# Two-layer modulated transformer with spatial gating, attention and gated feed-forward

A Trainium2 kernel in Tile, and a series of changes to it. Each change is traced through the code, then its result is given.

The kernel runs a spatially gated MLP, a convolutional feed-forward, an attention block and a second feed-forward over latent and context tokens. Most large matmuls split their operands into a rounded `hi` and a remainder `lo` in float32r and add three products in PSUM, where `psA` has two slots of two banks and `psB` four slots of one bank. Python generators, advanced by `step` and `tick`, interleave modulation columns, weight loads, normalisation and the flips into `xT` with the main matmul loops. Intermediate rows, flipped activations and attention outputs pass through DRAM tiles such as `xs`, `xT` and `oscr`. Tracked tile accesses order the engines and the DMAs, and slots of a tag are taken in the order of first writes.

## The inputs

The reference program's inputs, by name, type and shape:

~~~text
x: float32 [1, 1024, 1024]
c: float32 [1, 1024]
ctx: float32 [1, 256, 1024]
c_ctx: float32 [1024]
ada_w: float32 [2, 1024, 6144]
ada_b: float32 [2, 6144]
norm_g: float32 [2, 4, 1024]
a_w_in: float32 [1, 1024, 4096]
a_ln_g: float32 [1, 2048]
a_ln_b: float32 [1, 2048]
a_w_s: float32 [1, 8, 128, 128]
a_b_s: float32 [1, 8, 128]
a_w_out: float32 [1, 2048, 1024]
b_w_qkv: float32 [1, 1024, 1536]
b_b_qkv: float32 [1, 1536]
b_sink: float32 [1, 16]
b_w_o: float32 [1, 1024, 1024]
f_w_up: float32 [2, 1024, 5632]
f_conv_w: float32 [2, 3, 2816]
f_conv_b: float32 [2, 2816]
f_w_down: float32 [2, 2816, 1024]
~~~

## The kernel

This version passes the check below. Parts that the changes do not touch are left out, as marked.

~~~python
from contextlib import ExitStack
import numpy as np
import concourse.bass as bass
import concourse.tile as tile
from concourse import mybir
from concourse.masks import make_identity
from concourse._compat import with_exitstack
F32 = mybir.dt.float32
F32R = mybir.dt.float32r
AF = mybir.ActivationFunctionType
ALU = mybir.AluOpType
P = 128
D = 1024
KD = D // P
SEQ = 1024
CTX = 256
E = 2048
FFN = 2816
NF = FFN // P
EPS = 1e-6
BIG = 1.0e30
HD = 64
NH = 16
NKV = 4
FB = 4
# ... lines 26 to 31 left out
):
# ... lines 33 to 35 left out
        def __init__(self, eng, name):
            self.eng, self.name = eng, name
        def __getattr__(self, op):
            fn = getattr(self.eng, op)
            def call(*a, **kw):
                ins = fn(*a, **kw)
                if self.name in pins:
                    tc.keep_in_program_order(ins)
                return ins
            return call
    V, S, G, T = Engine(nc.vector, "V"), Engine(nc.scalar, "S"), Engine(nc.gpsimd, "G"), Engine(nc.tensor, "T")
    Q = Engine(nc.sync, "Q")
    const = ctx.enter_context(tc.tile_pool(name="const", bufs=1))
    sb = ctx.enter_context(tc.tile_pool(name="sb", bufs=1))
    ps = ctx.enter_context(tc.tile_pool(name="ps", bufs=1, space=bass.MemoryType.PSUM))
    dr = ctx.enter_context(tc.tile_pool(name="dr", bufs=1, space=bass.MemoryType.DRAM))
    uid = [0]
    def nm(s):
        uid[0] += 1
        return f"{s}_{uid[0]}"
    def t_raw():
        return sb.tile([P, 1024], F32, name=nm("raw"), tag="raw", bufs=3)
    def t_row(dt=F32, shape=(P, 1024)):
        return sb.tile(list(shape), dt, name=nm("row"), tag="row", bufs=7)
    def t_tmp(shape=(P, 648), dt=F32):
        return sb.tile(list(shape), dt, name=nm("tmp"), tag="tmp", bufs=8)
    def t_big(shape, dt=F32R):
        return sb.tile(list(shape), dt, name=nm("big"), tag="big", bufs=8)
    def t_act(shape=(P, 2, 644), dt=F32R):
        return sb.tile(list(shape), dt, name=nm("act"), tag="act", bufs=6)
    def t_y(shape=(P, 5, 1024), dt=F32):
        return sb.tile(list(shape), dt, name=nm("y"), tag="y", bufs=1)
    def t_acc():
        return sb.tile([P, 1024], F32, name=nm("acc"), tag="acc", bufs=2)
    def t_gate():
        return sb.tile([P, 1024], F32, name=nm("gate"), tag="gate", bufs=2)
    def t_sm(w=2):
        return sb.tile([P, w], F32, name=nm("sm"), tag="sm", bufs=24)
    def t_w(tag, dt=F32R, shape=(P, 1024)):
        return sb.tile(list(shape), dt, name=nm(tag), tag=tag, bufs=4)
    def psA(shape=(P, 2, 512)):
        return ps.tile(list(shape), F32, name=nm("psA"), tag="psA", bufs=2)
    def psB(shape=(P, 512)):
        return ps.tile(list(shape), F32, name=nm("psB"), tag="psB", bufs=4)
    def wsplit(dview, a):
        raw = t_raw()
        Q.dma_start(raw.rearrange("p (a b) -> p a b", a=a), dview)
        hi, lo = t_w("wh"), t_w("wl")
        S.copy(hi, raw)
        V.tensor_sub(lo, raw, hi)
        return hi.rearrange("p (a b) -> p a b", a=a), lo.rearrange("p (a b) -> p a b", a=a)
    def w_cols(w, col):
        return wsplit(w[:, col:col + P].rearrange("(k p) n -> p k n", p=P), KD)
    def w_rows(w, row, col):
        return wsplit(w[row:row + 2 * P, col:col + 512].rearrange("(k p) n -> p k n", p=P), 2)
    def mm3(p, wh, wl, xh, xl, first, last):
        T.matmul(p, wh, xh, start=first, stop=False)
        T.matmul(p, wh, xl, start=False, stop=False)
        T.matmul(p, wl, xh, start=False, stop=last)
    vec = lambda v: v.rearrange("(k p) -> k p", p=P)
    def load_rows(dviews):
        R = sum(v.shape[0] for v in dviews)
        rows = t_tmp((P, P))
        o = 0
        for v in dviews:
            Q.dma_start(rows[o:o + v.shape[0], :], v)
            o += v.shape[0]
        return rows, R
    def cols_of(rows, R, name, wide=False):
        p = psA((P, P)) if wide else psB((P, P))
        T.transpose(out=p[:, :R], in_=rows[:R, :], identity=ident[:R, :R])
        cols = const.tile([P, R], F32, name=name)
        V.tensor_copy(cols, p[:, :R])
        return cols
    ident = const.tile([P, P], F32, name="ident")
    make_identity(nc, ident)
    ones = const.tile([P, P], F32, name="ones")
    G.memset(ones, 1.0)
    mhalf = const.tile([P, 1], F32, name="mhalf")
    G.memset(mhalf, -0.5)
    mone = const.tile([P, 2], F32, name="mone")
    G.memset(mone, -1.0)
    rstT = const.tile([P, 96], F32, name="rstT")
    modc = const.tile([P, 8, 2, 8], F32, name="modc")
    crows, cR = load_rows([vec(c_in[0]), vec(cctx_in)])
    S.activation(crows[:cR, :], crows[:cR, :], AF.Silu)
    ccols = cols_of(crows, cR, "ccols")
    slots = {}
    def mod_cols(l, m, s):
        if (l, m) not in slots:
            slots[(l, m)] = len(slots)
        return modc[:, slots[(l, m)], s, :]
    def finish_cols(l, m, s, p, ks):
        dst = mod_cols(l, m, s)[:, ks]
        V.tensor_tensor(out=dst, in0=p, in1=abcols[:, 48 * l + 8 * m:48 * l + 8 * m + 8][:, ks], op=ALU.add)
        if m in (1, 4):
            o = 32 * l + (0 if m == 1 else 16)
            V.scalar_tensor_tensor(out=dst, in0=dst, scalar=1.0, in1=ngcols[:, o:o + 8][:, ks],
                                   op0=ALU.add, op1=ALU.mult)
    def ada_steps(l, m, streams):
        accs = [t_acc() for _ in streams]
        for k in range(KD):
            raw = t_raw()
            Q.dma_start(raw, ada_w[l, k * P:(k + 1) * P, m * D:(m + 1) * D])
            for s, acc in zip(streams, accs):
                cc = ccols[:, 8 * s + k:8 * s + k + 1]
                if k == 0:
                    V.tensor_scalar(out=acc, in0=raw, scalar1=cc, scalar2=None, op0=ALU.mult)
                else:
                    V.scalar_tensor_tensor(out=acc, in0=raw, scalar=cc, in1=acc, op0=ALU.mult, op1=ALU.add)
            yield
        if m in (2, 5):
            bb, ng = t_row(), t_row()
            Q.dma_start(bb, ada_b[l, m * D:(m + 1) * D].partition_broadcast(P))
            Q.dma_start(ng, norm_g[l, 1 if m == 2 else 3].partition_broadcast(P))
            for s, acc in zip(streams, accs):
                g = t_gate()
                for h in range(2):
                    hs = slice(h * 512, (h + 1) * 512)
                    p = psB()
                    T.matmul(p, ones, acc[:, hs], start=True, stop=True)
                    V.tensor_tensor(out=g[:, hs], in0=p, in1=bb[:, hs], op=ALU.add)
                V.tensor_tensor(out=g, in0=g, in1=ng, op=ALU.mult)
                gates[(l, m, s)] = g
        else:
            for s, acc in zip(streams, accs):
                p = psB()
                for k in range(KD):
                    T.matmul(p[:, k:k + 1], acc[:, k * P:(k + 1) * P], ones[:, 0:1], start=True, stop=True)
                finish_cols(l, m, s, p[:, 0:KD], slice(0, KD))
        yield
    gates = {}
    def chain(*gens):
        for g in gens:
            yield from g
    def step(gen, n=1):
        for _ in range(n):
            next(gen, None)
    xs = [None] + [dr.tile([10 * P, D], F32, name=f"xs{i}") for i in range(1, 4)]
    xT = [dr.tile([P, KD, 10 * P], F32, name=f"xT{i}") for i in range(4)]
    vscr = [dr.tile([5 * P, E], F32, name=f"vscr{i}") for i in range(2)]
    qscr = dr.tile([SEQ, 2 * D], F32, name="qscr")
    qraw = dr.tile([3, P, 512], F32, name="qraw")
    oscr = dr.tile([P, KD, 2, SEQ], F32, name="oscr")
    woscr = dr.tile([2, KD, P, 2, 512], F32, name="woscr")
    def src_row(stage, t):
        if stage == 0:
            return x_in[0, t * P:(t + 1) * P, :] if t < 8 else ctx_in[0, (t - 8) * P:(t - 7) * P, :]
        return xs[stage][t * P:(t + 1) * P, :]
    nrst = [0]
    def rstd_of(src):
        junk = t_tmp((P, 1024), mybir.dt.bfloat16)
        r = rstT[:, nrst[0]:nrst[0] + 1]
        nrst[0] += 1
        ss = t_sm(1)
        S.activation(junk, src, AF.Square, accum_out=ss)
        G.tensor_scalar(out=ss, in0=ss, scalar1=1.0 / D, scalar2=EPS, op0=ALU.mult, op1=ALU.add)
        G.tensor_tensor(out=r, in0=ss, in1=mhalf, op=ALU.pow)
        return r
    def normed(src, dst):
        r = rstd_of(src)
        G.tensor_scalar(out=dst, in0=src, scalar1=r, scalar2=0.0, op0=ALU.mult, op1=ALU.add)
    def flip(stage, t, xn, wide=False):
        xt = t_row(shape=(P, KD, P))
        pw = psA((P, KD, P)) if wide else None
        pq = [pw[:, 4 * q:4 * q + 4, :] if wide else psB((P, 4, P)) for q in range(2)]
        for k in range(KD):
            T.transpose(out=pq[k // 4][:, k % 4, :], in_=xn[:, k * P:(k + 1) * P], identity=ident)
        for q in range(2):
            S.copy(xt[:, 4 * q:4 * q + 4, :], pq[q])
        S.dma_start(xT[stage][:, :, t * P:(t + 1) * P], xt)
        return xt
    def hk(hb, z, k):
        if (z, k // 2) not in hb:
            hb[z, k // 2] = t_big((P, 2, 648))
        return hb[z, k // 2][:, k % 2, :]
    def build(hb, stage, l, mi, segs, zeros, W):
        tms = {}
        def load(k):
            tms[k] = t_tmp()
            for a, b in zeros:
                G.memset(tms[k][:, a:b], 0.0)
            for col, tok, n in segs:
                Q.dma_start(tms[k][:, col:col + n], xT[stage][:, k, tok:tok + n])
        load(0)
        load(1)
        yield
        for k in range(KD):
            if k + 2 < KD:
                load(k + 2)
            tm = tms.pop(k)
            for col, tok, n in segs:
                s = 0 if tok < SEQ else 1
                V.tensor_scalar(out=tm[:, col:col + n], in0=tm[:, col:col + n],
                                scalar1=mod_cols(l, mi + 1, s)[:, k:k + 1], scalar2=mod_cols(l, mi, s)[:, k:k + 1],
                                op0=ALU.mult, op1=ALU.add)
            S.copy(hk(hb, 0, k)[:, 0:W], tm[:, 0:W])
            V.tensor_sub(hk(hb, 1, k)[:, 0:W], tm[:, 0:W], hk(hb, 0, k)[:, 0:W])
            yield
    def halo(hb, xt, l, mi, c, col):
        tm = t_sm(KD)
        V.tensor_tensor(out=tm, in0=xt[:, :, c], in1=mod_cols(l, mi + 1, 0), op=ALU.mult)
        V.tensor_tensor(out=tm, in0=tm, in1=mod_cols(l, mi, 0), op=ALU.add)
        for q in range(KD // 2):
            V.tensor_copy(hb[0, q][:, :, col], tm[:, 2 * q:2 * q + 2])
            V.tensor_sub(hb[1, q][:, :, col], tm[:, 2 * q:2 * q + 2], hb[0, q][:, :, col])
    def up_cols(p, w, hb, c0, hw, halves=(0, 1)):
        wh, wl = w
        for k in range(KD):
            for i, (a, z) in enumerate(((wh, 0), (wh, 1), (wl, 0))):
                b = hk(hb, z, k)
                for h in halves:
                    T.matmul(p[:, h, :hw], a[:, k, :], b[:, c0 + h * hw:c0 + (h + 1) * hw],
                             start=(k == 0 and i == 0), stop=(k == KD - 1 and i == 2))
    def wo_steps():
        for k in range(KD):
            raw = t_raw()
            Q.dma_start(raw, w_o[0, k * P:(k + 1) * P, :])
            hi, lo = t_w("wh"), t_w("wl")
            S.copy(hi, raw)
            V.tensor_sub(lo, raw, hi)
            for z, (w, eng) in enumerate(((hi, S), (lo, G))):
                eng.dma_start(woscr[:, k, :, z, :].rearrange("h p n -> p h n"),
                              w.bitcast(F32).rearrange("p (h n) -> p h n", h=2))
            yield
    active, mode = [], {"wide": False}
    def tick():
        for gen in list(active):
            if next(gen, 1):
                active.remove(gen)
    def flushes(wide=False):
        while active:
            mode["wide"] = wide
            tick()
            mode["wide"] = False
            yield
# ... lines 272 to 291 left out
    def post_norm(stage, t, y, gate, on_flip=None):
        xr = t_row()
        Q.dma_start(xr, src_row(stage, t))
        r = rstd_of(y)
        yield 0
        scaled = V.scalar_tensor_tensor(out=y, in0=y, scalar=r, in1=gate, op0=ALU.mult, op1=ALU.mult)
        if stage != 2:
            tc.keep_in_program_order(scaled)
        V.tensor_tensor(out=xr, in0=xr, in1=y, op=ALU.add)
        yield 0
        normed(xr, y)
        S.dma_start(xs[stage + 1][t * P:(t + 1) * P, :], xr)
        yield 0
        yield 0
        xt = flip(stage + 1, t, y, mode["wide"])
        if on_flip:
            on_flip(t, xt)
    def lazy_y():
        box = []
        def y():
            if not box:
                box.append(t_y())
            return box[0]
        return y
    def down_group(w, f0, nf, acts, joff, y, first, order, last=None, build=iter(()), mids=()):
        units = {}
        def get(h, u):
            if (h, u) not in units:
                n = min(2, nf - 2 * u)
                units[(h, u)] = w_rows(w, (f0 + 2 * u) * P, h * 512)
            return units[(h, u)]
        part = {}
        def mms(h, i, fs):
            if (h, i) not in part:
                part[(h, i)] = psB()
            j = joff[i]
            for f in fs:
                wh, wl = get(h, f // 2)
                ah, al = acts[f // 2]
                mm3(part[(h, i)], ah[:, f % 2, j:j + P], al[:, f % 2, j:j + P], wh[:, f % 2, :], wl[:, f % 2, :],
                    f == 0, f == nf - 1)
        def one(h, i, f0=0):
            mms(h, i, range(f0, nf))
            p = part.pop((h, i))
            yv = y()[:, i, h * 512:(h + 1) * 512]
            if first:
                S.copy(yv, p)
            else:
                V.tensor_tensor(out=yv, in0=p, in1=yv, op=ALU.add)
# ... lines 341 to 358 left out
    def finisher(stage, tiles, y, gate, order, final, on_flip=None):
        halfway = {}
        def last(h, i):
            t = tiles[i]
            if h == 0:
                if final:
                    halfway[i] = final_norm(stage, t, y()[:, i, :], gate(t))
                    next(halfway[i])
                return
            tick()
            pn = halfway[i] if final else post_norm(stage, t, y()[:, i, :], gate(t), on_flip)
            next(pn)
            active.append(pn)
        return last
    LAT, MIX = [0, 1, 2, 3, 4], [5, 6, 7, 8, 9]
# ... lines 374 to 393 left out
        def accum(self, ks):
            for k in ks:
                cc = ccols[:, k:k + 1]
                if k == 0:
                    V.tensor_scalar(out=self.av, in0=self.rvs[k], scalar1=cc, scalar2=None, op0=ALU.mult)
                else:
                    V.scalar_tensor_tensor(out=self.av, in0=self.rvs[k], scalar=cc, in1=self.av,
                                           op0=ALU.mult, op1=ALU.add)
        def total(self):
            k0, nk = self.k0, self.nk
            p = pts[k0][:, 1, 256:256 + 2 * nk]
            for s in range(2):
                for n in range(nk):
                    T.matmul(p[:, s * nk + n:s * nk + n + 1], self.av[:, s, n * P:(n + 1) * P], ones[:, 0:1],
                             start=True, stop=True)
        def finish(self):
            k0, nk = self.k0, self.nk
            p = pts[k0][:, 1, 256:256 + 2 * nk]
            for s in (1, 0):
                finish_cols(0, s, 0, p[:, s * nk:(s + 1) * nk], slice(k0, k0 + nk))
    raws, w0, pts, tms = {}, {}, {}, {}
    def w_load(u, nb=0):
        raws[nb, u] = t_raw()
        Q.dma_start(raws[nb, u].rearrange("p (a b) -> p a b", a=2),
                    w_in[0][u * 256:u * 256 + 2 * P, E + nb * 512:E + nb * 512 + 512]
                    .rearrange("(k p) n -> p k n", p=P))
    def w_hi(u, nb=0):
        hi, lo = t_w("wh"), t_w("wl")
        w0[nb, u] = (hi.rearrange("p (a b) -> p a b", a=2), lo.rearrange("p (a b) -> p a b", a=2))
        S.copy(hi, raws[nb, u])
        raws[nb, u] = (raws[nb, u], hi, lo)
    def w_lo(u, nb=0):
        raw, hi, lo = raws.pop((nb, u))
        V.tensor_sub(lo, raw, hi)
    def flip_x(k):
        pts[k] = psA()
        for i in range(5):
            T.transpose(out=pts[k][:, i // 4, (i % 4) * P:(i % 4 + 1) * P], in_=xn0[:, i, k * P:(k + 1) * P],
                        identity=ident)
    def x_hi(k):
        pt, tm = pts[k], t_tmp()
        gg, sh = mod_cols(0, 1, 0)[:, k:k + 1], mod_cols(0, 0, 0)[:, k:k + 1]
        S.activation(tm[:, 0:512], pt[:, 0, :], AF.Identity, bias=sh, scale=gg)
        S.activation(tm[:, 512:640], pt[:, 1, 0:128], AF.Identity, bias=sh, scale=gg)
        S.copy(hk(hb0, 0, k)[:, 0:640], tm[:, 0:640])
        tms[k] = tm
    def x_lo(k):
        V.tensor_sub(hk(hb0, 1, k)[:, 0:640], tms[k][:, 0:640], hk(hb0, 0, k)[:, 0:640])
    def head_mm(k, part):
        wh, wl = w0[0, k // 2]
        a, b = ((0, 0), (0, 1), (1, 0))[part]
        for i in range(5):
            T.matmul(pl0[i], hk(hb0, b, k)[:, i * P:(i + 1) * P], (wh, wl)[a][:, k % 2, :],
                     start=(k == 0 and part == 0), stop=(k == KD - 1 and part == 2))
    def cols_in(rows, R, name):
        p = psA((P, P))[:, :R]
        T.transpose(out=p, in_=rows[:R, :], identity=ident[:R, :R])
        cl = const.tile([P, R], F32, name=name)
        V.tensor_copy(cl, p)
        return cl
# ... lines 454 to 555 left out
    head_mm(7, 2)
    pins.clear()
    w0_next = w0[1, 0]
    cols = {}
    def more_cols():
        lnr, lR = load_rows([vec(ln_g[0]), vec(ln_b[0]), conv_b.rearrange("l (k p) -> (l k) p", p=P)])
        cr = [load_rows([conv_w[l].rearrange("i (k p) -> (i k) p", p=P)]) for l in range(2)]
        yield
        lncols = cols_of(lnr, lR, "lncols", True)
        cols["lng"], cols["lnb"] = lncols[:, 0:16], lncols[:, 16:32]
        for l in range(2):
            cols["cb", l] = lncols[:, 32 + NF * l:32 + NF * (l + 1)]
            yield
            cols["cw", l] = cols_of(*cr[l], f"cwcols{l}", True)
    wsc = [t_row(F32R, (P, 4, 2, P)) for _ in range(2)]
    Bs = [t_row(shape=(P, 8, P)) for _ in range(2)]
    def prep_ws():
        wt = t_row()
        Q.dma_start(wt.rearrange("p (g q) -> p g q", g=8), w_s[0].rearrange("g p q -> p g q"))
        bb = t_row()
        Q.dma_start(bb, b_s[0].rearrange("g p -> (g p)").partition_broadcast(P))
        wst = t_row()
        yield
        p = psA((P, 8, P))
        for g in range(8):
            T.transpose(out=p[:, g, :], in_=wt[:, g * P:(g + 1) * P], identity=ident)
        V.tensor_copy(wst, p.rearrange("p a b -> p (a b)"))
        for q in range(2):
            wq = wst[:, 512 * q:512 * q + 512].rearrange("p (g q) -> p g q", g=4)
            S.copy(wsc[q][:, :, 0, :], wq)
            V.tensor_sub(wsc[q][:, :, 1, :], wq, wsc[q][:, :, 0, :])
        yield
        p = psA((P, 8, P))
        for q in range(2):
            T.matmul(p[:, 4 * q:4 * q + 4, :], ones, wst[:, 512 * q:512 * q + 512], start=True, stop=True)
        for f in range(16):
            V.scalar_tensor_tensor(out=Bs[f // 8][:, f % 8, :], in0=p[:, f // 2, :],
                                   scalar=cols["lnb"][:, f:f + 1], in1=bb[:, f // 2 * P:(f // 2 + 1) * P],
                                   op0=ALU.mult, op1=ALU.add)
        yield
    def gmlp(si, hb, tiles, gate, extra, between, pre_last, on_flip=None, head=None):
        order = list(range(5))
        st = const.tile([P, 5, 24], F32, name=nm("st"))
# ... lines 599 to 602 left out
        for nb in range(4):
            if nb or not head:
                pA = psA()
                pl = [psB() for _ in range(4)] + [pA[:, 0, :]]
            for u in range(4 if nb or not head else 0):
                wh, wl = nxt
                if u < 3:
                    nxt = w_rows(w_in[0], (u + 1) * 256, E + nb * 512)
                elif nb < 3:
                    nxt = w_rows(w_in[0], 0, E + (nb + 1) * 512)
                else:
                    nxt = w_cols(w_in[0], 0)
                for k in range(2):
                    kk = 2 * u + k
                    for i in range(5):
                        hs = slice(i * P, (i + 1) * P)
                        mm3(pl[i], hk(hb, 0, kk)[:, hs], hk(hb, 1, kk)[:, hs], wh[:, k, :], wl[:, k, :], kk == 0, kk == KD - 1)
                step(between)
                if nb > 0:
                    step(extra)
            for i in range(5):
                vt = t_tmp((P, 512))
# ... lines 625 to 637 left out
        def v_load(f):
            vs = t_row(shape=(P, 5, P))
            Q.dma_start(vs, vscr[si][:, f * P:(f + 1) * P].rearrange("(i p) c -> p i c", p=P))
            for i in range(5):
                G.tensor_scalar(out=vs[:, i, :], in0=vs[:, i, :], scalar1=rs[:, i:i + 1],
                                scalar2=nmr[:, i:i + 1], op0=ALU.mult, op1=ALU.add)
            vh, vl = t_tmp((P, 5, P), F32R), t_tmp((P, 5, P), F32R)
            S.copy(vh, vs)
            V.tensor_sub(vl, vs, vh)
            vn[f] = (vh, vl)
        def u_part(f):
# ... lines 649 to 655 left out
            us[f] = u.rearrange("p a b -> p (a b)")
        def s_part(f, wide=False):
            vh, vl = vn.pop(f)
            uf = us.pop(f)
            g = f // 2
            wc = wsc[g // 4][:, g % 4]
            if wide:
                pw = psA((P, 2, 2, 2 * P))
                pq = [pw[:, 0], pw[:, 1], psB((P, 2, 2 * P))]
            else:
                pq = [psB((P, 2, 2 * P)) for _ in range(3)]
            for i in range(5):
                p = pq[i // 2][:, i % 2, :]
                T.matmul(p, vh[:, i, :], wc.rearrange("p a b -> p (a b)"), start=True, stop=False)
                T.matmul(p[:, 0:P], vl[:, i, :], wc[:, 0, :], start=False, stop=True)
            s = t_tmp((P, 5, P))
            Bf = Bs[f // 8][:, f % 8, :]
            lg = cols["lng"][:, f:f + 1]
            for z in (1, 0):
                for q in range(3):
                    n = min(2, 5 - 2 * q)
                    sq = s[:, 2 * q:2 * q + n, :]
                    V.scalar_tensor_tensor(out=sq, in0=pq[q][:, 0:n, z * P:(z + 1) * P], scalar=lg,
                                           in1=Bf.unsqueeze(1).to_broadcast([P, n, P]) if z else sq,
                                           op0=ALU.mult, op1=ALU.add)
            sf = s.rearrange("p a b -> p (a b)")
            V.tensor_tensor(out=sf, in0=sf, in1=uf, op=ALU.mult)
            if f // 2 not in acts:
                acts[f // 2] = (t_act(), t_act())
            ah, al = acts[f // 2]
            S.copy(ah[:, f % 2, 0:640], sf)
            V.tensor_sub(al[:, f % 2, 0:640], sf, ah[:, f % 2, 0:640])
        groups = [(0, 2), (2, 4), (6, 4), (10, 6)]
        def group(g, last=None, build=iter(()), mids=()):
            f0, n = groups[g]
            down_group(w_out[0], f0, n, [acts[m] for m in range(f0 // 2, (f0 + n) // 2)], joff, y, g == 0, order,
                       last, build, mids)
        ws = {0: nxt}
        u_part(0)
        v_load(0)
        u_part(1)
        v_load(1)
        for f in range(16):
            if f + 2 < 16:
                u_part(f + 2)
            if f in (3, 7, 11):
                group((f - 3) // 4)
            if f < 14:
                s_part(f)
            if f + 2 < 16:
                v_load(f + 2)
            step(extra)
        acts[7] = (t_act(), t_act())
        group(3, finisher(0, tiles, y, gate, order, False, on_flip), pre_last(),
              (lambda: s_part(14, True), lambda: s_part(15, True)))
    def ffn(l, stage, hb, W, nb, tiles, joff, gate, final, extra, pre_last, n_extra=1, first_f=None):
        hw, nbh = W // 2, 1 if nb <= 512 else 2
        bw = nb // nbh
        halves = tuple(range(nbh))
        order = list(range(len(tiles)))
        y = lazy_y()
        groups = [4, 4, 4, 4, 6]
        ahead = {}
        pend = []
        f = 0
        cw = cols["cw", l]
        def ab(f, fi, acts):
            if f == 0 and first_f:
                w0b, wa, w1b, catch_up = first_f
                both = psA()
                for n, wb in enumerate((w0b, w1b)):
                    ahead[n] = both[:, n:n + 1, :]
                    up_cols(ahead[n], wb, hb, 2, bw, halves)
                pb = ahead.pop(0)
                pa = psA()
                up_cols(pa, wa, hb, 0, hw, (0,))
                catch_up()
                up_cols(pa, wa, hb, 0, hw, (1,))
            else:
                wa = w_cols(w_up[l], f * P)
                pa = psA()
                up_cols(pa, wa, hb, 0, hw)
                if f in ahead:
                    pb = ahead.pop(f)
                else:
                    wb = w_cols(w_up[l], FFN + f * P)
                    pb = psA()
                    up_cols(pb, wb, hb, 2, bw, halves)
            a = t_tmp()
            S.copy(a[:, 0:W].rearrange("p (a b) -> p a b", a=2), pa[:, :, 0:hw])
            cv = t_tmp()
            c = cv[:, 0:nb]
            G.tensor_scalar(out=c, in0=a[:, 2:2 + nb], scalar1=cw[:, NF + f:NF + f + 1],
                            scalar2=cols["cb", l][:, f:f + 1], op0=ALU.mult, op1=ALU.add)
            V.scalar_tensor_tensor(out=c, in0=a[:, 1:1 + nb], scalar=cw[:, f:f + 1], in1=c,
                                   op0=ALU.mult, op1=ALU.add)
            V.scalar_tensor_tensor(out=c, in0=a[:, 3:3 + nb], scalar=cw[:, 2 * NF + f:2 * NF + f + 1], in1=c,
                                   op0=ALU.mult, op1=ALU.add)
            S.activation(c, c, AF.Gelu_apprx_tanh)
            c2 = c.rearrange("p (a b) -> p a b", a=nbh)
            V.tensor_tensor(out=c2, in0=pb[:, 0:nbh, 0:bw], in1=c2, op=ALU.mult)
            if fi % 2 == 0:
                acts.append((t_act(), t_act()))
            ah, al = acts[-1]
            S.copy(ah[:, fi % 2, 0:nb], c)
            V.tensor_sub(al[:, fi % 2, 0:nb], c, ah[:, fi % 2, 0:nb])
        for gi, gn in enumerate(groups):
            acts, f0 = [], f
            for fi in range(gn):
                ab(f, fi, acts)
                f += 1
                step(extra, n_extra)
                if fi == 0 and pend:
                    pend.pop()()
            if gi < len(groups) - 1:
                pend.append(lambda f0=f0, gn=gn, acts=acts, gi=gi:
                            down_group(w_down[l], f0, gn, acts, joff, y, gi == 0, order))
        down_group(w_down[l], f0, gn, acts, joff, y, False, order,
                   finisher(stage, tiles, y, gate, order, final), pre_last())
    hold = {}
    def gate_of(l, m):
        return lambda t: gates[(l, m, 0 if t < 8 else 1)]
    def flip0():
        xr = {}
        for n in range(len(MIX) + 1):
# ... lines 781 to 784 left out
            if n >= 1:
                flip(0, MIX[n - 1], xr[n - 1], True)
            yield
    def pre_b0():
        hold["h"] = {}
        return build(hold["h"], 0, 0, 0, [(0, 5 * P, 3 * P), (3 * P, SEQ, 256)], [], 640)
    gmlp(0, hb0, LAT, gate_of(0, 2),
         chain(ada_steps(0, 0, (1,)), ada_steps(0, 1, (1,)), ada_steps(0, 2, (0, 1))),
         chain(more_cols(), prep_ws(), flip0()), pre_b0, head=(pl0, w0_next))
    def pre_f0a():
        hold["h"] = {}
        return build(hold["h"], 1, 0, 3, [(2, 0, 640)], [(0, 2), (642, 644)], 644)
    def on5(t, xt):
        if t == 5:
            halo(hold["h"], xt, 0, 3, 0, 642)
    gmlp(1, hold["h"], MIX, gate_of(0, 2), chain(ada_steps(0, 3, (0, 1)), ada_steps(0, 4, (0, 1))),
         flushes(True), pre_f0a, on5)
    def pre_f0b():
        hold["h2"] = {}
        return build(hold["h2"], 1, 0, 3, [(1, 639, 385), (388, SEQ, 256)], [(0, 1), (386, 388), (644, 648)], 648)
# ... lines 805 to 807 left out
    def pre_qa():
        hold["h"] = {}
        return build(hold["h"], 2, 1, 0, [(0, 0, 640)], [], 640)
# ... lines 811 to 832 left out
    def prep_k(t, kd=None):
        if kd is None:
            kd = t_tmp((P, NKV, 2, HD))
        kv = kst[t // 5][:, t % 5, :].rearrange("p (h d) -> p h d", h=NKV)
        for j in range(2):
            G.tensor_copy(kd[:, :, j, :], kv)
        kdup[t] = kd
    def qkv_post(t, blk, w):
        if blk == 2:
# ... lines 842 to 850 left out
            VV = hold["VV"]
# ... lines 852 to 864 left out
    def run_post(n=1):
        for _ in range(n):
            old = list(stores)
            stores.clear()
            if posts:
                posts.pop(0)()
            for fn in old:
                fn()
    def qkv(hb, tiles, extra, after, park):
        blks = (2, 0, 1)
        nxt = w_rows(w_qkv[0], 0, 2 * 512)
# ... lines 876 to 910 left out
    KH, KL = {}, {}
    def q_load(j, b):
        qr = t_row()
        Q.dma_start(qr, qscr[j * P:(j + 1) * P, b * 1024:(b + 1) * 1024])
        qrows[(j, b)] = qr
    def q_prep(j, g):
        pq = psB((P, 4, P))
        qr = qrows[(j, g // 2)]
        for h in range(4):
            c = (4 * (g % 2) + h) * P
            T.transpose(out=pq[:, h, :], in_=qr[:, c:c + P], identity=ident)
        qs = t_tmp((P, 4, P), F32R)
        S.copy(qs, pq)
        qst[(j, g)] = qs
    def build_k(t):
        p = psB((P, NKV, P))
        kd = kdup.pop(t)
        cs = slice(t * P, (t + 1) * P)
        for g in range(NKV):
            T.transpose(out=p[:, g, :], in_=kd[:, g].rearrange("p a b -> p (a b)"), identity=ident)
        for g in range(NKV):
            S.copy(KH[g][:, cs], p[:, g, :])
            V.tensor_sub(KL[g][:, cs], p[:, g, :], KH[g][:, cs])
    def first_k(g):
        KH[g], KL[g] = t_big((P, 1280)), t_big((P, 1280))
        p = psA((P, 4, P))
        for n, t in enumerate((8, 9, 0, 1)):
            T.transpose(out=p[:, n, :], in_=kdup[t][:, g].rearrange("p a b -> p (a b)"), identity=ident)
        for n, c in ((0, 1024), (2, 0)):
            ks = KH[g][:, c:c + 2 * P].rearrange("p (a b) -> p a b", a=2)
            S.copy(ks, p[:, n:n + 2, :])
            V.tensor_sub(KL[g][:, c:c + 2 * P].rearrange("p (a b) -> p a b", a=2), p[:, n:n + 2, :], ks)
    hold["qb"] = {}
    qb_build = build(hold["qb"], 2, 1, 0, [(0, 5 * P, 3 * P), (3 * P, SEQ, 256)], [], 640)
    def after_a(bi, u):
        if bi == 0 and u == 3:
            step(g1gen, 3)
        if bi == 2:
            step(qb_build, 3 if u == 0 else 2)
# ... lines 950 to 967 left out
    maskw = const.tile([P, 640], F32, name="mask")
# ... lines 969 to 974 left out
    NM = 24
    snk = const.tile([P, NH], F32, name="snk")
    Q.dma_start(snk, sink_in[0].partition_broadcast(P))
    nsnk = const.tile([P, NH], F32, name="nsnk")
    V.tensor_scalar(out=nsnk, in0=snk, scalar1=-1.0, scalar2=None, op0=ALU.mult)
    pairs = [(j, g, pr) for j in range(8) for g in range(4) for pr in range(2)]
    HEAD = 2
# ... lines 982 to 992 left out
    def merged(j, g, pr):
        return 8 <= 8 * j + 2 * g + pr < NM
    def att_a(j, g, pr):
        k0, kts = geo[j]
        NL, NK = (len(kts) - 2) * P, len(kts) * P
# ... lines 998 to 1019 left out
        for h in range(2):
# ... lines 1021 to 1023 left out
            T.matmul(sc[:, h, :], lh, KH[g][:, 1024:1280], start=True, stop=False)
            T.matmul(sc[:, h, :], lh, KL[g][:, 1024:1280], start=False, stop=True)
        for h in range(2):
            V.tensor_tensor_reduce(out=Pt[h][:, 0:NL], in0=sl[:, h, 0:NL], in1=mk_, scale=1.0,
                                   scalar=nsnk[:, h0 + h:h0 + h + 1], op0=ALU.add, op1=ALU.min,
                                   accum_out=mx[:, 2 + h:3 + h])
            V.tensor_tensor_reduce(out=Pt[h][:, NL:NK], in0=sc[:, h, :], in1=maskw[:, 0:256], scale=1.0,
                                   scalar=mx[:, 2 + h:3 + h], op0=ALU.add, op1=ALU.min, accum_out=mx[:, h:h + 1])
        softmax(Pt, mx, es, dn, h0, NK)
        at[(j, g, pr)] = Pt
    qkv(hold["h"], LAT, g1gen, after_a, False)
    qkv(hold["qb"], MIX, g1gen, after_b, True)
    run_post(20)
    VV = hold["VV"]
    def att_b(j, g, pr):
# ... lines 1039 to 1041 left out
        for a in range(0, nk, 2):
            n = min(2, nk - a)
            pt = psB((P, 2, 2, P))
            for b in range(n):
                for h in range(2):
                    T.transpose(out=pt[:, b, h, :], in_=Pt[h][:, (a + b) * P:(a + b + 1) * P], identity=ident)
            S.copy(PTh[:, a:a + n], pt[:, 0:n])
            V.tensor_sub(PTl[:, a:a + n], pt[:, 0:n], PTh[:, a:a + n])
        at[(j, g, pr)] = (PTh, PTl)
    orow = {}
    def att_c(j, g, pr):
        kts = geo[j][1]
        nk = len(kts)
        if merged(j, g, pr):
            kts = kts[-2:] + kts[:-2]
        if j not in orow:
            orow[j] = t_row(shape=(P, KD, P))
        o = orow[j]
        PTh, PTl = at.pop((j, g, pr))
        po = psB((P, 2, P))
        for a in range(nk):
            lv = VV[:, kts[a], g, :]
            T.matmul(po, lv, PTh[:, a], start=(a == 0), stop=False)
            T.matmul(po, lv, PTl[:, a], start=False, stop=(a == nk - 1))
        ol = t_tmp((P, 2, P))
        S.copy(ol[0:HD], po[HD:P])
        for h in range(2):
            V.tensor_tensor(out=o[h * HD:(h + 1) * HD, 2 * g + pr, :], in0=po[0:HD, h, :], in1=ol[0:HD, h, :],
                            op=ALU.add)
        if g == 3 and pr == 1:
            oh, ol_ = t_row(F32R, (P, KD, P)), t_row(F32R, (P, KD, P))
            S.copy(oh, o)
            V.tensor_sub(ol_, o, oh)
            cs = slice(j * P, (j + 1) * P)
            S.dma_start(oscr[:, :, 0, cs], oh.bitcast(F32))
            Q.dma_start(oscr[:, :, 1, cs], ol_.bitcast(F32))
    def o_steps(tiles, small=False):
        nt = len(tiles)
        ys = [t_acc() if n < 2 else t_row() for n in range(nt)]
        kper = 2 if nt < 3 else 1
        cols0, wd = tiles[0] * P, nt * P
        wts, ocs = {}, {}
        def load(i):
            if i >= 2 * KD:
                return
            h, k = divmod(i, KD)
            w = t_row(F32R, (P, 2, 512)) if small else t_w("wh", F32R, (P, 2, 512))
            Q.dma_start(w.bitcast(F32), woscr[h, k])
            wts[i] = w
            if k % kper == 0:
                if small:
                    oc = t_row(F32R, (P, kper, 2, wd))
                else:
                    oc = sb.tile([P, kper, 2, wd], F32R, name=nm("oc"), tag="raw", bufs=3)
                Q.dma_start(oc.bitcast(F32), oscr[:, k:k + kper, :, cols0:cols0 + wd])
                for m in range(kper):
                    ocs[i + m] = oc[:, m]
        load(0)
        load(1)
        yield
        for h in range(2):
            pacc = [psB() for _ in range(nt)] if small else psA()
            for k in range(KD):
                load(h * KD + k + 2)
                w, oc = wts.pop(h * KD + k), ocs.pop(h * KD + k)
                for i in range(nt):
                    hs = slice(i * P, (i + 1) * P)
                    mm3(pacc[i] if small else pacc[:, i, :], oc[:, 0, hs], oc[:, 1, hs], w[:, 0], w[:, 1],
                        k == 0, k == KD - 1)
                yield
            for i in range(nt):
                S.copy(ys[i][:, h * 512:(h + 1) * 512], pacc[i] if small else pacc[:, i, :])
        for i in range(nt):
            active.append(post_norm(2, tiles[i], ys[i], gates[(1, 2, 0)], on_flip=on4))
            yield
    halos = []
    def on4(t, xt):
        if t == 4:
            halos.append(xt)
    LB, LC, LO = 2, 3, 2
    og = chain(*[o_steps(b) for b in ([0, 1], [2, 3], [4, 5])])
    done = 0
    sched = ((20, 36, 0, 19), (36, 52, 19, 19), (52, 66, 38, 19))
    def o_target(i):
        for a, b, lo, n in sched:
            if a <= i < b:
                return lo + n * (i - a + 1) // (b - a)
        return max([lo + n for a, b, lo, n in sched if b <= i], default=0)
    n_pairs = len(pairs)
    for i in range(n_pairs + LC):
        if i < n_pairs:
# ... lines 1133 to 1148 left out
            qkv_post(t, 1, w)
        if i in (23, 26, 29):
            run_post()
        if LB <= i < n_pairs + LB:
            att_b(*pairs[i - LB])
        if LC <= i:
            att_c(*pairs[i - LC])
        while done < o_target(i):
            step(og)
            done += 1
        tick()
        if i == n_pairs:
            w_first = [w_cols(w_up[1], c) for c in (FFN, 0, FFN + P)]
        if i == 57:
            hold["f1a"] = {}
            f1build = build(hold["f1a"], 3, 1, 3, [(2, 0, 512)], [(0, 2), (514, 516)], 516)
        if i >= 57:
            step(f1build)
    while next(og, 1) is None:
        tick()
    for _ in f1build:
        pass
    def catch_up():
        while not halos:
            tick()
        halo(hold["f1a"], halos[0], 1, 3, 0, 514)
    def late():
        yield
        for n, _ in enumerate(o_steps([6, 7], small=True)):
            tick()
            if n % 2 == 1:
                yield
        yield from flushes()
    def pre_f1b():
        hold["h"] = {}
        return build(hold["h"], 3, 1, 3, [(1, 511, 513)], [(0, 1), (514, 516)], 516)
    ffn(1, 3, hold["f1a"], 516, 512, [0, 1, 2, 3], [i * P for i in range(4)], gate_of(1, 5), True,
        chain(late(), ada_steps(1, 5, (0,))), pre_f1b, 2,
        (*w_first, catch_up))
    ffn(1, 3, hold["h"], 516, 512, [4, 5, 6, 7], [i * P for i in range(4)], gate_of(1, 5), True,
        flushes(), lambda: iter(()))
    while active:
        tick()
_INS = ['x', 'c', 'ctx', 'c_ctx', 'ada_w', 'ada_b', 'norm_g', 'a_w_in', 'a_ln_g', 'a_ln_b', 'a_w_s', 'a_b_s',
        'a_w_out', 'b_w_qkv', 'b_b_qkv', 'b_sink', 'b_w_o', 'f_w_up', 'f_conv_w', 'f_conv_b', 'f_w_down']
_OUTS = [((1, 1024, 1024), 'float32')]
def _rope_table():
# ... lines 1196 to 1199 left out
    col = (pos % 64).astype(np.float32)
    ang = np.concatenate([row[:, None] * inv, col[:, None] * inv], axis=-1).astype(np.float32)
    cos, sin = np.cos(ang), np.sin(ang)
    sc = np.float32(-(HD ** -0.5))
    return np.ascontiguousarray(np.concatenate([cos, sin, cos * sc, sin * sc], axis=-1).astype(np.float32))
def kernel(**inputs):
    import numpy as _np
    import concourse.bacc as _bacc
    import concourse.tile as _tile
    from concourse import mybir as _mybir
    from concourse.bass_utils import run_bass_kernel_spmd as _run
    nc = _bacc.Bacc("TRN2", target_bir_lowering=False, num_devices=1)
    arrays, args = {}, []
    data = {name: _np.ascontiguousarray(inputs[name]) for name in _INS}
    data["rope"] = _rope_table()
    for name in _INS + ["rope"]:
        a = data[name]
        arrays[f"in_{name}_dram"] = a
        args.append(nc.dram_tensor(f"in_{name}_dram", a.shape, _mybir.dt.from_np(a.dtype), kind="ExternalInput").ap())
    for i, (shape, dtype) in enumerate(_OUTS):
        dt = _mybir.dt.from_np(_np.dtype(dtype))
        args.append(nc.dram_tensor(f"out_{i}_dram", shape, dt, kind="ExternalOutput").ap())
# ... lines 1222 to 1227 left out
~~~

## The check

Each version is built for the chip and then run in the instruction-level simulator with its race detector on. The run must end, and the outputs must be finite and agree with the reference within bounds. A version can fail by a data race (a PSUM bank conflict among them), a semaphore race, a deadlock, NaN or inf, wrong values, a read of memory that it has not written, or a refusal by the build. The simulator fills memory that was never written with NaN and refuses most reads of bytes that still belong to an earlier tile. Tile gives a tile its slot at its first write; tiles of one tag take their slots in the order in which the code first writes them, while other ready work may be reordered; a deadlock over slots is found when the kernel is built.

## Change 1, to the kernel above

~~~diff
--- before.py
+++ after.py
@@ -198,11 +198,12 @@
     def flip(stage, t, xn, wide=False):
         xt = t_row(shape=(P, KD, P))
         pw = psA((P, KD, P)) if wide else None
-        pq = [pw[:, 4 * q:4 * q + 4, :] if wide else psB((P, 4, P)) for q in range(2)]
-        for k in range(KD):
-            T.transpose(out=pq[k // 4][:, k % 4, :], in_=xn[:, k * P:(k + 1) * P], identity=ident)
         for q in range(2):
-            S.copy(xt[:, 4 * q:4 * q + 4, :], pq[q])
+            p = pw[:, 4 * q:4 * q + 4, :] if wide else psB((P, 4, P))
+            for k in range(4):
+                kk = 4 * q + k
+                T.transpose(out=p[:, k, :], in_=xn[:, kk * P:(kk + 1) * P], identity=ident)
+            S.copy(xt[:, 4 * q:4 * q + 4, :], p)
         S.dma_start(xT[stage][:, :, t * P:(t + 1) * P], xt)
         return xt
     def hk(hb, z, k):
@@ -565,8 +566,8 @@
         cols["lng"], cols["lnb"] = lncols[:, 0:16], lncols[:, 16:32]
         for l in range(2):
             cols["cb", l] = lncols[:, 32 + NF * l:32 + NF * (l + 1)]
-            yield
             cols["cw", l] = cols_of(*cr[l], f"cwcols{l}", True)
+        yield
     wsc = [t_row(F32R, (P, 4, 2, P)) for _ in range(2)]
     Bs = [t_row(shape=(P, 8, P)) for _ in range(2)]
     def prep_ws():
@@ -721,12 +722,9 @@
         cw = cols["cw", l]
         def ab(f, fi, acts):
             if f == 0 and first_f:
-                w0b, wa, w1b, catch_up = first_f
-                both = psA()
-                for n, wb in enumerate((w0b, w1b)):
-                    ahead[n] = both[:, n:n + 1, :]
-                    up_cols(ahead[n], wb, hb, 2, bw, halves)
-                pb = ahead.pop(0)
+                wb, wa, catch_up = first_f
+                pb = psA()
+                up_cols(pb, wb, hb, 2, bw, halves)
                 pa = psA()
                 up_cols(pa, wa, hb, 0, hw, (0,))
                 catch_up()
@@ -735,12 +733,9 @@
                 wa = w_cols(w_up[l], f * P)
                 pa = psA()
                 up_cols(pa, wa, hb, 0, hw)
-                if f in ahead:
-                    pb = ahead.pop(f)
-                else:
-                    wb = w_cols(w_up[l], FFN + f * P)
-                    pb = psA()
-                    up_cols(pb, wb, hb, 2, bw, halves)
+                wb = w_cols(w_up[l], FFN + f * P)
+                pb = psA()
+                up_cols(pb, wb, hb, 2, bw, halves)
             a = t_tmp()
             S.copy(a[:, 0:W].rearrange("p (a b) -> p a b", a=2), pa[:, :, 0:hw])
             cv = t_tmp()
@@ -1074,7 +1069,7 @@
             V.tensor_sub(ol_, o, oh)
             cs = slice(j * P, (j + 1) * P)
             S.dma_start(oscr[:, :, 0, cs], oh.bitcast(F32))
-            Q.dma_start(oscr[:, :, 1, cs], ol_.bitcast(F32))
+            G.dma_start(oscr[:, :, 1, cs], ol_.bitcast(F32))
     def o_steps(tiles, small=False):
         nt = len(tiles)
         ys = [t_acc() if n < 2 else t_row() for n in range(nt)]
@@ -1114,10 +1109,13 @@
         for i in range(nt):
             active.append(post_norm(2, tiles[i], ys[i], gates[(1, 2, 0)], on_flip=on4))
             yield
-    halos = []
+    built, halos = [], []
     def on4(t, xt):
         if t == 4:
-            halos.append(xt)
+            if built:
+                halo(hold["f1a"], xt, 1, 3, 0, 514)
+            else:
+                halos.append(xt)
     LB, LC, LO = 2, 3, 2
     og = chain(*[o_steps(b) for b in ([0, 1], [2, 3], [4, 5])])
     done = 0
@@ -1158,7 +1156,7 @@
             done += 1
         tick()
         if i == n_pairs:
-            w_first = [w_cols(w_up[1], c) for c in (FFN, 0, FFN + P)]
+            w_first = [w_cols(w_up[1], c) for c in (FFN, 0)]
         if i == 57:
             hold["f1a"] = {}
             f1build = build(hold["f1a"], 3, 1, 3, [(2, 0, 512)], [(0, 2), (514, 516)], 516)
@@ -1169,9 +1167,11 @@
     for _ in f1build:
         pass
     def catch_up():
-        while not halos:
+        built.append(True)
+        while active:
             tick()
-        halo(hold["f1a"], halos[0], 1, 3, 0, 514)
+        for xt in halos:
+            on4(4, xt)
     def late():
         yield
         for n, _ in enumerate(o_steps([6, 7], small=True)):
~~~

The change reworks flip to transpose and copy one half at a time, groups the column steps of more_cols, drops the early w1b product in ffn, stores ol_ through gpsimd, and drains active in catch_up. Two things are to be checked: whether halo writes column 514 of hold["f1a"] before the second half of pa reads it, and whether xt kept in halos holds its row slot without blocking that drain.

`build` copies columns 0 to 515 into `hold["f1a"]`, with a zero at 514, and is finished before `ffn`. The `pb` product reads columns 2 to 513, and the first half of `pa` reads 0 to 257. Then `catch_up` sets `built` and ticks until `active` is empty, so `on4` for tile 4 reaches `halo` once, directly or through `halos`. The second half, columns 258 to 515, is written after that call, and its matmuls wait for column 514.

`o_target(65)` is 57, the whole of three blocks of 19 steps, so `post_norm` for tiles 4 and 5 is appended at `i = 65`. The ticks at 65 and 66 give each two of five advances. `halos` is therefore empty when the drain starts, and `halo` reads `xt` in the tick that flips it. Two `xr` and two `xt` tiles need 4 of 7 `row` slots, each freed by its own readers. `pb` and `pa` fill both `psA` slots, but `flip` takes `psB` there because `mode["wide"]` is False.

Verdict: it passes the check.

Result: the version passed the check.

## Change 2, to the kernel above

~~~diff
--- before.py
+++ after.py
@@ -198,11 +198,12 @@
     def flip(stage, t, xn, wide=False):
         xt = t_row(shape=(P, KD, P))
         pw = psA((P, KD, P)) if wide else None
-        pq = [pw[:, 4 * q:4 * q + 4, :] if wide else psB((P, 4, P)) for q in range(2)]
-        for k in range(KD):
-            T.transpose(out=pq[k // 4][:, k % 4, :], in_=xn[:, k * P:(k + 1) * P], identity=ident)
         for q in range(2):
-            S.copy(xt[:, 4 * q:4 * q + 4, :], pq[q])
+            p = pw[:, 4 * q:4 * q + 4, :] if wide else psB((P, 4, P))
+            for k in range(4):
+                kk = 4 * q + k
+                T.transpose(out=p[:, k, :], in_=xn[:, kk * P:(kk + 1) * P], identity=ident)
+            S.copy(xt[:, 4 * q:4 * q + 4, :], p)
         S.dma_start(xT[stage][:, :, t * P:(t + 1) * P], xt)
         return xt
     def hk(hb, z, k):
@@ -565,8 +566,8 @@
         cols["lng"], cols["lnb"] = lncols[:, 0:16], lncols[:, 16:32]
         for l in range(2):
             cols["cb", l] = lncols[:, 32 + NF * l:32 + NF * (l + 1)]
-            yield
             cols["cw", l] = cols_of(*cr[l], f"cwcols{l}", True)
+        yield
     wsc = [t_row(F32R, (P, 4, 2, P)) for _ in range(2)]
     Bs = [t_row(shape=(P, 8, P)) for _ in range(2)]
     def prep_ws():
@@ -1074,7 +1075,7 @@
             V.tensor_sub(ol_, o, oh)
             cs = slice(j * P, (j + 1) * P)
             S.dma_start(oscr[:, :, 0, cs], oh.bitcast(F32))
-            Q.dma_start(oscr[:, :, 1, cs], ol_.bitcast(F32))
+            G.dma_start(oscr[:, :, 1, cs], ol_.bitcast(F32))
     def o_steps(tiles, small=False):
         nt = len(tiles)
         ys = [t_acc() if n < 2 else t_row() for n in range(nt)]
~~~

The change makes flip transpose and copy one half at a time, computes all more_cols columns in a single step, and issues the store of ol_ from gpsimd instead of sync. Two things are to be checked: whether o_steps loads oscr only after both the scalar and gpsimd stores have landed, and whether each half p in flip is fully transposed before its copy and stays intact until that copy has read it.

`att_c` stores `oh` with `S.dma_start` and `ol_` with `G.dma_start`; both are F32 views, so neither store casts. The last stores for blocks `[0, 1]`, `[2, 3]` and `[4, 5]` are written at `i` = 18, 34 and 50, and `o_target` starts their loads at 20, 36 and 52. Block `[6, 7]` starts after the loop. `oscr` is a tracked tile, so each load waits for the completion of both stores. The DMA page of the Trainium skill states that the full semaphore count means all data has landed, whichever queue issued the transfer.

In `flip`, four 128-column transposes fill 512 fp32 values: one `psB` bank, or one bank of the two-bank `psA` tile. `S.copy` reads all of `p`, so it waits for all four. A `psB` slot is reused only after that copy, and with `wide` the second half lies in the other bank.

`more_cols` now yields 2 times, `prep_ws` 3 and `flip0` 6. These 11 fit the 12 `step(between)` calls, so every flip precedes `build`.

Verdict: it passes the check.

Result: the version passed the check.

## Change 3, to the kernel above

~~~diff
--- before.py
+++ after.py
@@ -109,8 +109,11 @@
         return cols
     ident = const.tile([P, P], F32, name="ident")
     make_identity(nc, ident)
-    ones = const.tile([P, P], F32, name="ones")
-    G.memset(ones, 1.0)
+    ones_r = const.tile([P, P], F32R, name="ones")
+    ones_f = t_tmp((P, P))
+    G.memset(ones_f, 1.0)
+    S.copy(ones_r, ones_f)
+    ones = ones_r.bitcast(F32)
     mhalf = const.tile([P, 1], F32, name="mhalf")
     G.memset(mhalf, -0.5)
     mone = const.tile([P, 2], F32, name="mone")
@@ -150,10 +153,14 @@
             Q.dma_start(ng, norm_g[l, 1 if m == 2 else 3].partition_broadcast(P))
             for s, acc in zip(streams, accs):
                 g = t_gate()
+                hi, lo = t_w("wh"), t_w("wl")
+                S.copy(hi, acc)
+                V.tensor_sub(lo, acc, hi)
                 for h in range(2):
                     hs = slice(h * 512, (h + 1) * 512)
                     p = psB()
-                    T.matmul(p, ones, acc[:, hs], start=True, stop=True)
+                    T.matmul(p, ones_r, hi[:, hs], start=True, stop=False)
+                    T.matmul(p, ones_r, lo[:, hs], start=False, stop=True)
                     V.tensor_tensor(out=g[:, hs], in0=p, in1=bb[:, hs], op=ALU.add)
                 V.tensor_tensor(out=g, in0=g, in1=ng, op=ALU.mult)
                 gates[(l, m, s)] = g
@@ -704,7 +711,7 @@
                 s_part(f)
             if f + 2 < 16:
                 v_load(f + 2)
-            step(extra)
+            step(extra, 2 - f % 2)
         acts[7] = (t_act(), t_act())
         group(3, finisher(0, tiles, y, gate, order, False, on_flip), pre_last(),
               (lambda: s_part(14, True), lambda: s_part(15, True)))
~~~

The change stores ones as float32r with a float32 view, splits acc into hi and lo for the gate matmuls, and steps extra more often in the f loop of gmlp. Two things are to be checked: whether the wh and wl slots can serve the gate tiles among the weight tiles in first-write order, and whether the two ones_r matmuls accumulate the column sum of acc accurately in p.

The first `gmlp` gets an `extra` chain of 3 × 9 = 27 yields. The `nb` loop steps it 12 times, and `step(extra, 2 - f % 2)` adds 15 by the end of `f = 9`, so the gates are written there, before `group(3)`. Each stream writes one `wh` and one `wl` tile, paired as in `wsplit`, so both four-slot tags keep one order. `hi` and `lo` are read by the four matmuls written next, whose two `psB` slots are freed by the adds of `bb`. Earlier weight pairs are freed by their own matmuls, which write PSUM and need no `wh` or `wl` slot, so no circle forms.

`hi` is `acc` rounded to float32r, `lo` is the remainder, and 1.0 survives the rounding in `ones_r`. `p` is 512 fp32 values, one bank, with `start=True` on the `hi` matmul alone. The PSUM page of the Trainium skill states that a matmul without that flag adds where the written bits are set. `p` therefore holds the sum of `hi` plus `lo` over 128 partitions, which is the column sum of `acc` up to the rounding of `lo`.

Verdict: it passes the check.

Result: the version passed the check.

## Change 4, on top of change 2

~~~diff
--- before.py
+++ after.py
@@ -566,6 +566,7 @@
         cols["lng"], cols["lnb"] = lncols[:, 0:16], lncols[:, 16:32]
         for l in range(2):
             cols["cb", l] = lncols[:, 32 + NF * l:32 + NF * (l + 1)]
+            yield
             cols["cw", l] = cols_of(*cr[l], f"cwcols{l}", True)
         yield
     wsc = [t_row(F32R, (P, 4, 2, P)) for _ in range(2)]
@@ -1075,7 +1076,7 @@
             V.tensor_sub(ol_, o, oh)
             cs = slice(j * P, (j + 1) * P)
             S.dma_start(oscr[:, :, 0, cs], oh.bitcast(F32))
-            G.dma_start(oscr[:, :, 1, cs], ol_.bitcast(F32))
+            Q.dma_start(oscr[:, :, 1, cs], ol_.bitcast(F32))
     def o_steps(tiles, small=False):
         nt = len(tiles)
         ys = [t_acc() if n < 2 else t_row() for n in range(nt)]
~~~

The change adds a yield per layer to more_cols while keeping its final yield, and moves the store of ol_ back to the sync queue. Two things are to be checked: whether every step of chain(more_cols(), prep_ws(), flip0()) runs before build reads xT[0], and whether o_steps reads oscr only after the stores of oh and ol_ have landed.

`more_cols` now yields once after its loads, once in each of two layer trips and once at its end: 4 times. `prep_ws` yields 3 times, and `flip0` yields once per trip of `range(len(MIX) + 1)`, 6 times, which makes 13. `step(between)` runs once per `u`; with `head` given, `nb = 0` has no `u` trips, so there are 3 × 4 = 12 calls. The twelfth stops at the yield of trip `n = 4`, after the flip of `MIX[3]`, token tile 8. Trip `n = 5`, which flips tile 9 into columns 1152 to 1279 of `xT[0]`, is never reached.

`pre_b0` passes the segment `(3 * P, SEQ, 256)`, so `load` in `build` reads columns 1024 to 1279 of `xT[0]`. Half of them were never written, and the simulator has filled them with NaN. On a chip the values would be wrong as well, since nothing computed them.

The `oscr` stores are sound: `o_steps` reads a tracked tile and waits for both completions. The attention comes later, so the read in `build` is met first.

Verdict: it produces NaN or inf.

Result: the version produced NaN or inf.

~~~text
NonfiniteError: xT0_90 has 16384 nan elements, 50%
~~~
